# A change to a kernel

A Trainium2 kernel in Tile. Each change is traced through the code before it is run; then its result is given, and at the end why.

## The inputs

From the reference program:

~~~python
D_MODEL = 1024
BATCH = 1
SEQ = 512
DEPTH = 1
N_MEM = 256
RMS_EPS = 1e-6
GN_EPS = 1e-5
ATT_HEADS = 8
ATT_HEAD_DIM = 64
ATT_WIDTH = ATT_HEADS * ATT_HEAD_DIM
ROT_DIM = ATT_HEAD_DIM // 4
ROPE_THETA = 500000.0
DILATED_PATTERNS = ((128, 1), (512, 4), (2048, 16))
RET_HEADS = 4
RET_HEAD_DIM = 128
RET_WIDTH = RET_HEADS * RET_HEAD_DIM
RET_CHUNK = 128
RET_ROPE_THETA = 10000.0
MIX_WIDTH = ATT_WIDTH + RET_WIDTH
IN_PROJ_WIDTH = 3 * ATT_WIDTH + 4 * RET_WIDTH
XATT_HEADS = 4
XATT_HEAD_DIM = D_MODEL // XATT_HEADS
FFN_HIDDEN = -(-(8 * D_MODEL) // (3 * 256)) * 256
kernel_name = "hymba_dilated_retention_hybrid_layer"
_drawn_inputs = setup_inputs
def setup_inputs(seed: int = 0) -> dict:
    key = jax.random.key(seed)
    ks = jax.random.split(key, 20)
    def w(k, shape, fan_in):
        return jax.random.normal(k, shape, jnp.float32) * (fan_in ** -0.5)
    def gain(k, n):
        return 1.0 + 0.05 * jax.random.normal(k, (DEPTH, n), jnp.float32)
    return {
        "x": jax.random.normal(ks[0], (BATCH, SEQ, D_MODEL), jnp.float32),
        "mem": jax.random.normal(ks[1], (BATCH, N_MEM, D_MODEL), jnp.float32),
        "pre_mix_g": gain(ks[2], D_MODEL),
        "post_mix_g": gain(ks[3], D_MODEL),
        "w_in": w(ks[4], (DEPTH, D_MODEL, IN_PROJ_WIDTH), D_MODEL),
        "attn_gn_g": gain(ks[5], ATT_WIDTH),
        "ret_gn_g": gain(ks[6], RET_WIDTH),
        "w_out": w(ks[7], (DEPTH, MIX_WIDTH, D_MODEL), MIX_WIDTH),
        "pre_mem_g": gain(ks[8], D_MODEL),
        "post_mem_g": gain(ks[9], D_MODEL),
        "mem_norm_g": gain(ks[10], D_MODEL),
        "w_q_mem": w(ks[11], (DEPTH, D_MODEL, D_MODEL), D_MODEL),
        "w_kv_mem": w(ks[12], (DEPTH, D_MODEL, 2 * D_MODEL), D_MODEL),
        "w_o_mem": w(ks[13], (DEPTH, D_MODEL, D_MODEL), D_MODEL),
        "pre_ffn_g": gain(ks[14], D_MODEL),
        "post_ffn_g": gain(ks[15], D_MODEL),
        "w_gate_up": w(ks[16], (DEPTH, D_MODEL, 2 * FFN_HIDDEN), D_MODEL),
        "w_down": w(ks[17], (DEPTH, FFN_HIDDEN, D_MODEL), FFN_HIDDEN),
    }
def setup_inputs(seed=0):
    import zlib
    import numpy as np
    out = dict(_drawn_inputs(seed))
    spreads = {}
    factors = {'ret_gn_g': 2.731}
    for name, (base, spread) in spreads.items():
        noise = np.random.default_rng([zlib.crc32(name.encode()), seed]).standard_normal(out[name].shape)
        drawn = base * np.exp(spread * noise) if base else spread * noise
        out[name] = __import__('jax').numpy.asarray(drawn.astype(out[name].dtype))
    for name, factor in factors.items():
        out[name] = (out[name] * factor).astype(out[name].dtype)
    return out
~~~

## The kernel

This version passes the check below.

~~~python
import math
from contextlib import ExitStack
import numpy as np
import concourse.bass as bass
import concourse.tile as tile
from concourse import mybir
from concourse.masks import make_identity
from concourse._compat import with_exitstack
F32 = mybir.dt.float32
F32R = mybir.dt.float32r
BF16 = mybir.dt.bfloat16
I32 = mybir.dt.int32
AF = mybir.ActivationFunctionType
ALU = mybir.AluOpType
AX = mybir.AxisListType
P = 128
D = 1024
S = 512
NM = 256
KT = D // P
TB = S // P
AH, AD = 8, 64
RH, RD = 4, 128
ROT = 16
XH, XD = 4, 256
FF = 2816
FT = FF // P
EPS = 1e-6
GN_EPS = 1e-5
PATTERNS = ((128, 1), (512, 4), (2048, 16))
NEG = -1.0e30
@with_exitstack
def hybrid_layer(ctx, tc, t, out):
    nc = tc.nc
    cp = ctx.enter_context(tc.tile_pool(name="cp", bufs=1))
    up = ctx.enter_context(tc.tile_pool(name="up", bufs=20))
    rawp = ctx.enter_context(tc.tile_pool(name="rawp", bufs=2))
    wk = ctx.enter_context(tc.tile_pool(name="wk", bufs=6))
    sm = ctx.enter_context(tc.tile_pool(name="sm", bufs=4))
    psp = ctx.enter_context(tc.tile_pool(name="psp", bufs=8, space=bass.MemoryType.PSUM))
    cnt = [0]
    def uname(p):
        cnt[0] += 1
        return f"{p}{cnt[0]}"
    def bank(name):
        return psp.tile([P, 512], F32, tag="ps", name=uname(name))
    def unit(name, dt=F32):
        return up.tile([P, 2048], dt, tag="u", name=uname(name))
    def pair(name):
        return unit(name + "h", F32R), unit(name + "l", F32R)
    def work(name):
        return wk.tile([P, 512], F32, tag="w2k", name=uname(name))
    def row(name):
        return wk.tile([P, D], F32, tag="w4k", name=uname(name), bufs=2)
    def junk():
        return wk.tile([P, D], BF16, tag="junk", name=uname("junk"), bufs=1)
    def small(shape, name):
        big = math.prod(shape[1:]) > 8
        return sm.tile(shape, F32, tag="big" if big else "tiny", name=uname(name), bufs=2 if big else 32)
    def cut(pr, *idx):
        return pr[0][idx], pr[1][idx]
    def part(pr, c0, n):
        return pr[0][:, c0:c0 + n], pr[1][:, c0:c0 + n]
    def mm3(o, sta, mov, start, stop):
        (sh, sl), (mh, ml) = sta, mov
        nc.tensor.matmul(o, lhsT=sh, rhs=mh, start=start, stop=False)
        nc.tensor.matmul(o, lhsT=sh, rhs=ml, start=False, stop=False)
        nc.tensor.matmul(o, lhsT=sl, rhs=mh, start=False, stop=stop)
    def split(src, hi, lo, scale=None):
        if scale is None:
            nc.scalar.copy(hi, src)
            nc.vector.tensor_sub(lo, src, hi.bitcast(F32))
        else:
            nc.scalar.mul(hi, src, scale)
            nc.vector.scalar_tensor_tensor(lo, src, scale, hi.bitcast(F32), op0=ALU.mult, op1=ALU.subtract)
    chunks = [(name, i) for name, idx in (
        ("w_in", range(14)), ("w_kv", range(8)), ("w_out", (2, 3, 0, 1)), ("w_q", range(4)), ("w_o", range(4)),
        ("w_gu", range(FT)), ("w_dn", range(FT // 2))) for i in idx]
    loaded, fetched = {}, {}
    def fetch(key):
        fetched[key] = raw = rawp.tile([P, 2048], F32, tag="raw", name=uname("raw"))
        nc.sync.dma_start(raw, t[key[0]][key[1]])
    raws, was, sums, wbs = {}, {}, {}, {}
    def blocks_fetch(f):
        chunks.remove(("w_gu", f))
        raws[f] = rawp.tile([P, 2048], F32, tag="raw", name=uname("raw"))
        nc.sync.dma_start(raws[f], t["w_gu"][f])
    def blocks_sum(f, names):
        if f not in sums:
            sums[f] = unit("sums")
        a11, a12, a22, a21 = (raws[f][:, i * 512:(i + 1) * 512] for i in range(4))
        s2, s4, s1, s3 = (sums[f][:, i * 512:(i + 1) * 512] for i in range(4))
        for name in names:
            e = nc.gpsimd if name in ('s3', 's4') else nc.vector
            if name == "s1":
                e.tensor_add(s1, a21, a22)
            else:
                e.tensor_sub(*{"s2": (s2, s1, a11), "s3": (s3, a11, a21), "s4": (s4, a12, s2)}[name])
    def blocks_a(f, n=1536, m=768):
        w = was[f] = pair("wa")
        for c0 in range(0, n, m):
            c = slice(c0, c0 + m)
            nc.scalar.copy(w[0][:, c], raws[f][:, c])
        for c0 in range(0, n, m):
            c = slice(c0, c0 + m)
            nc.scalar.mul(w[1][:, c], w[0][:, c].bitcast(F32), -1.0)
        nc.gpsimd.dma_start(w[1][:, :n], t["w_gu"][f][:, :n], accum_op=ALU.add)
    def blocks_b(f, i):
        if f not in wbs:
            wbs[f] = pair("wb")
        split(sums[f][:, i * 1024:(i + 1) * 1024], *part(wbs[f], i * 1024, 1024))
    def load(pieces=1, swap=False):
        key = chunks.pop(0)
        src = t[key[0]][key[1]]
        raw = fetched.pop(key, None)
        w = pair("w")
        if raw is None:
            raw = rawp.tile([P, 2048], F32, tag="raw", name=uname("raw"))
            n = 2048 // pieces
            for i in range(pieces):
                c = slice(i * n, (i + 1) * n)
                nc.sync.dma_start(raw[:, c], src[:, c])
        n = 2048 // max(2, pieces)
        for i in range(max(2, pieces)):
            c = slice(i * n, (i + 1) * n)
            if swap and i == 0:
                nc.vector.tensor_copy(w[0][:, c], raw[:, c])
                nc.vector.tensor_sub(w[1][:, c], raw[:, c], w[0][:, c].bitcast(F32))
            else:
                split(raw[:, c], w[0][:, c], w[1][:, c])
        loaded[key] = w
    def take(name, i, ahead=2):
        while (name, i) not in loaded:
            load()
        while chunks and len(loaded) - 1 < ahead:
            load()
        return loaded.pop((name, i))
    def ahead(name, i):
        while (name, i) in chunks:
            load()
    def rsqrt(v, n, name, e=None):
        e = e or nc.vector
        y = small([P, n], name + "y")
        w = small([P, n], name + "w")
        if n == 1:
            nv = small([P, 1], name + "n")
            e.tensor_scalar(y.bitcast(I32), v.bitcast(I32), -0.5, 1597463007.0, op0=ALU.mult, op1=ALU.add)
            e.tensor_scalar_mul(nv, v, -0.5)
            for _ in range(3):
                e.tensor_scalar(w, y, y, nv, op0=ALU.mult, op1=ALU.mult)
                e.tensor_scalar(y, w, 1.5, y, op0=ALU.add, op1=ALU.mult)
            return y
        nc.vector.tensor_scalar(y.bitcast(I32), v.bitcast(I32), -0.5, 1597463007.0, op0=ALU.mult, op1=ALU.add)
        for _ in range(3):
            nc.vector.tensor_mul(w, y, y)
            nc.vector.scalar_tensor_tensor(w, w, -0.5, v, op0=ALU.mult, op1=ALU.mult)
            nc.vector.scalar_tensor_tensor(y, w, 1.5, y, op0=ALU.add, op1=ALU.mult)
        return y
    def row_rstd(rows, n, width, name, eps=EPS, e=None):
        ss = small([P, n], name + "s")
        for i, r in enumerate(rows):
            nc.scalar.activation(junk()[:, :width], r, AF.Square, accum_out=ss[:, i:i + 1])
        v = small([P, n], name + "v")
        (e or nc.vector).tensor_scalar(v, ss, 1.0 / width, eps, op0=ALU.mult, op1=ALU.add)
        return rsqrt(v, n, name, e)
    def load_rows(name):
        x = [unit("x") for _ in range(2)]
        for i in range(2):
            nc.sync.dma_start(x[i].rearrange("p (b d) -> p b d", b=2),
                              t["x"][i * 256:(i + 1) * 256, :].rearrange("(b p) d -> p b d", p=P))
        return [x[b // 2][:, (b % 2) * D:(b % 2 + 1) * D] for b in range(TB)]
    def load_gains(*names):
        u = unit("g")
        out = []
        for i, name in enumerate(names):
            src = t[name]
            out.append(u[:, i * D:(i + 1) * D])
            nc.sync.dma_start(out[-1], bass.AP(tensor=src.tensor, offset=src.offset, ap=[[0, P], [1, D]]))
        return out
    def bcast_row(col, n, dst):
        ps = bank("bc")
        for b in range(n):
            dg = wk.tile([P, P], F32, tag="diag", name=uname("diag"), bufs=1)
            nc.vector.tensor_scalar_mul(dg, ident, col[:, b:b + 1])
            nc.tensor.matmul(ps[:, b * P:(b + 1) * P], lhsT=ones, rhs=dg, start=True, stop=True)
        nc.vector.tensor_copy(dst, ps[:, :n * P])
    gT = cp.tile([P, 3, KT], F32, name="gT")
    nc.scalar.dma_start(gT, t["gT"])
    hT = [pair("hT") for _ in range(2)]
    def hx(k, c0, n):
        return part(hT[k // 4], (k % 4) * S + c0, n)
    def load_xT(k, between=None):
        raw = work("xraw")
        nc.sync.dma_start(raw, t["xT"][:, k, :])
        if between:
            between()
        split(raw, *hx(k, 0, S), gT[:, 0, k:k + 1])
    ident = cp.tile([P, P], F32, name="ident")
    ones = cp.tile([P, P], F32, name="ones")
    nc.gpsimd.memset(ones, 1.0)
    make_identity(nc, ident)
    nc.scalar.mul(junk()[:, :1], ones[:, :1], ones[:, :1])
    load_xT(0, lambda: load(4, True))
    load_xT(1)
    load_xT(2)
    load_xT(3)
    load(2)
    for k in range(4, KT):
        load_xT(k)
    load()
    x = load_rows("x")
    load()
    w_rqk = [take("w_in", i, 0) for i in range(4)]
    rope = unit("rope").rearrange("p (c s) -> p c s", c=4)
    nc.sync.dma_start(rope, t["rope"])
    warm = bank("warm")
    for _ in range(10):
        nc.tensor.matmul(warm[:, :P], lhsT=ones, rhs=ones, start=True, stop=True)
    rqT, rkT = unit("rqT"), unit("rkT")
    pss = [bank("rqk") for _ in range(8)]
    def rqk(f, k):
        w = w_rqk[k // 2]
        mm3(pss[f], part(w, (k % 2) * D + f * P, P), hx(k, 0, S), k == 0, k == KT - 1)
    for k in range(4):
        for f in range(8):
            rqk(f, k)
    w_rqk[0] = w_rqk[1] = None
    ahead("w_in", 5)
    rstd0 = row_rstd(x, TB, D, "r0")
    rbc = None
    for f in range(8):
        for k in range(4, KT):
            rqk(f, k)
        ps = pss[f]
        if rbc is None:
            sc = work("sc")
            nc.scalar.copy(sc, ps)
            ps = sc
            pss[0] = None
            rbc = work("rbc")
            bcast_row(rstd0, TB, rbc)
            for i in range(4):
                nc.gpsimd.tensor_mul(rope[:, i, :], rope[:, i, :], rbc)
        dst = (rqT if f % 2 == 0 else rkT)[:, (f // 2) * S:(f // 2 + 1) * S]
        t1, t2 = work("t1"), work("t2")
        nc.vector.tensor_mul(t1, ps, rope[:, 0, :])
        nc.vector.tensor_mul(t2[0:64], ps[64:128], rope[64:128, 1, :])
        nc.vector.tensor_mul(t2[64:128], ps[0:64], rope[0:64, 1, :])
        nc.gpsimd.tensor_add(dst, t1, t2)
    w_rqk.clear()
    def tok_proj(c0, name, evict):
        ws = []
        def one(b):
            if b == 0:
                ws[:] = [take("w_in", c0, 1), take("w_in", c0 + 1, 2)]
            ps = bank(name)
            for k in range(KT):
                mm3(ps, hx(k, b * P, P), part(ws[k // 4], (k % 4) * 512, 512), k == 0, k == KT - 1)
            if b == TB - 1:
                ws.clear()
            evict(b, ps)
        return [lambda b=b: one(b) for b in range(TB)]
    rv, rg = unit("rv"), unit("rg")
    def evict_rv(b, ps):
        nc.scalar.mul(rv[:, b * 512:(b + 1) * 512], ps, rstd0[:, b:b + 1])
    def evict_rg(b, ps):
        nc.scalar.activation(rg[:, b * 512:(b + 1) * 512], ps, AF.Silu, scale=rstd0[:, b:b + 1])
    for f in tok_proj(4, "rv", evict_rv):
        f()
    rtab = unit("rtab")
    nc.sync.dma_start(rtab[:, :2 * 512], t["rtab"])
    decay, xi = (rtab[:, i * 512:(i + 1) * 512].rearrange("p (h s) -> p h s", h=RH) for i in range(2))
    zeta = cp.tile([P, RH], F32, name="zeta")
    nc.sync.dma_start(zeta, t["zeta"])
    lmask = cp.tile([P, S], F32, name="lmask")
    nc.sync.dma_start(lmask, t["lmask"])
    rgs = tok_proj(6, "rg", evict_rg)
    for f in rgs[:2]:
        f()
    yT = {}
    def yx(k, c0, n):
        return part(yT[k // 4], (k % 4) * S + c0, n)
    def y_transposed(src, k):
        if k // 4 not in yT:
            yT[k // 4] = pair("yT")
        ps = bank("yt")
        for b in range(TB):
            c = b * 512 + (k % 4) * P
            nc.tensor.transpose(ps[:, b * P:(b + 1) * P], src[:, c:c + P], ident)
        split(ps, *yx(k, 0, S), gT[:, 2, k:k + 1])
    off = [0, 512, 1024, 896]
    inn, key, state = {}, {}, {}
    def ret_inner(h):
        u = unit("ret")
        inn[h] = u
        ps, kt = bank("inn"), bank("kt")
        for c in range(TB):
            s0 = slice(h * S + c * P, h * S + (c + 1) * P)
            nc.tensor.matmul(ps[:, c * P:(c + 1) * P], lhsT=rkT[:, s0], rhs=rqT[:, s0], start=True, stop=True)
        for c in range(TB - 1):
            nc.tensor.transpose(kt[:, c * P:(c + 1) * P], rkT[:, h * S + c * P:h * S + (c + 1) * P], ident)
        nc.vector.tensor_mul(u[:, :512].rearrange("p (c s) -> p c s", c=TB), ps.rearrange("p (c s) -> p c s", c=TB),
                             decay[:, h, None, :].to_broadcast([P, TB, P]))
        nc.scalar.mul(u[:, 512:896], kt[:, :384], zeta[:, h:h + 1])
        nc.gpsimd.tensor_mul(u[:, 896:1280].rearrange("p (c s) -> p c s", c=TB - 1),
                             rqT[:, h * S + P:(h + 1) * S].rearrange("p (c s) -> p c s", c=TB - 1),
                             xi[:, h, None, :].to_broadcast([P, TB - 1, P]))
    def ret_state(h):
        u = inn[h]
        ps = bank("rs")
        for c in range(TB - 1):
            nc.tensor.matmul(ps[:, c * P:(c + 1) * P], lhsT=u[:, 512 + c * P:512 + (c + 1) * P],
                             rhs=rv[:, c * 512 + h * RD:c * 512 + (h + 1) * RD], start=True, stop=True)
        r = u[:, 1280:1664]
        nc.scalar.copy(r[:, :P], ps[:, :P])
        gamma = math.exp(P * math.log(1.0 - 2.0 ** (-5.0 - h)))
        for c in range(1, TB - 1):
            nc.vector.scalar_tensor_tensor(r[:, c * P:(c + 1) * P], r[:, (c - 1) * P:c * P], gamma,
                                           ps[:, c * P:(c + 1) * P], op0=ALU.mult, op1=ALU.add)
    def ret_outer(h):
        ro = bank("ro")
        u = inn.pop(h)
        st = small([P, TB, 6], "rst")
        mv = small([P, TB, 2], "rmv")
        for b in range(TB):
            o = ro[:, b * P:(b + 1) * P]
            nc.tensor.matmul(o, lhsT=u[:, b * P:(b + 1) * P], rhs=rv[:, b * 512 + h * RD:b * 512 + (h + 1) * RD],
                             start=True, stop=b == 0)
            if b:
                nc.tensor.matmul(o, lhsT=u[:, 896 + (b - 1) * P:896 + b * P], rhs=u[:, 1280 + (b - 1) * P:1280 + b * P],
                                 start=False, stop=True)
        for b in range(TB):
            nc.vector.bn_stats(st[:, b, :], ro[:, b * P:(b + 1) * P])
        for b in range(TB):
            nc.vector.bn_aggr(mv[:, b, :], st[:, b, :])
        v = small([P, TB], "rvv")
        nc.vector.tensor_scalar(v, mv[:, :, 1], GN_EPS, None, op0=ALU.add)
        rs = rsqrt(v, TB, "rr")
        z = work("rz")
        nb = small([P, TB], "rnb")
        nc.gpsimd.tensor_mul(nb, mv[:, :, 0], rs)
        nc.gpsimd.tensor_scalar_mul(nb, nb, -1.0)
        for b in range(TB):
            nc.scalar.activation(z[:, b * P:(b + 1) * P], ro[:, b * P:(b + 1) * P], AF.Identity,
                                 bias=nb[:, b:b + 1], scale=rs[:, b:b + 1])
        rgh = rg.rearrange("p (b h d) -> p b h d", b=TB, h=RH)[:, :, h, :]
        nc.gpsimd.tensor_mul(rgh, z.rearrange("p (b d) -> p b d", b=TB), rgh)
    def ret_out(h):
        y_transposed(rg, 4 + h)
    qk = [unit("qk", F32R) for _ in range(4)]
    kl = [unit("kl", F32R) for _ in range(2)]
    av = unit("av")
    ha, hb = slice(0, 64), slice(64, 128)
    def split_q(f, v):
        for i, (h, g) in enumerate(((ha, hb), (hb, ha))):
            o = qk[f][:, i * S:(i + 1) * S]
            nc.scalar.copy(o[h], v[h])
            nc.vector.tensor_sub(o[g], v[h], o[h].bitcast(F32))
    def split_k(f, v):
        for i, (h, g) in enumerate(((ha, hb), (hb, ha))):
            o = qk[f][:, (2 + i) * S:(3 + i) * S]
            nc.scalar.copy(o[h], v[h])
            lo = kl[f // 2][:, (f % 2 * 2 + i) * S:(f % 2 * 2 + i + 1) * S]
            nc.vector.tensor_sub(lo[h], v[h], o[h].bitcast(F32))
            nc.scalar.copy(o[g], o[h].bitcast(F32))
            nc.gpsimd.dma_start(lo[g], lo[h])
    hr = ROT // 2
    swap = [*range(hr, ROT), *range(hr), *range(ROT, 32)]
    late = []
    def flush():
        while late:
            fn, f, v = late.pop()
            fn(f, v)
    def head_proj(c0, store, name):
        ws = {}
        def one(f):
            if f % 2 == 0:
                ws[0] = take("w_in", c0 + f // 2)
            w = ws[0]
            ps = bank(name)
            for k in range(KT):
                mm3(ps, part(w, k * 256 + (f % 2) * P, P), hx(k, 0, S), k == 0, k == KT - 1)
            t1, t2 = work("t1"), work("t2")
            nc.vector.tensor_mul(t1, ps, rope[:, 2, :])
            nc.vector.stream_shuffle(t2, ps, swap)
            e = nc.vector if f == 3 else nc.gpsimd
            e.tensor_mul(t2, t2, rope[:, 3, :])
            e.tensor_add(t1, t1, t2)
            flush()
            late.append((store, f, t1))
        return [lambda f=f: one(f) for f in range(4)]
    def evict_av(b, ps):
        nc.scalar.mul(av[:, b * 512:(b + 1) * 512], ps, rstd0[:, b:b + 1])
    scale = AD ** -0.5
    poff = [512 + 384, 1024, 512, 0]
    sbank = [(2, 0), (2, 256), (1, 0), (0, 0)]
    pts, pTs, oTb, lsum = {}, {}, {}, {}
    ya = unit("ya")
    def att_scores(h):
        pr, hh = h // 2, h % 2
        k0 = (pr % 2 * 2 + hh) * S
        if hh == 0:
            lsum[pr] = small([P, TB, 2], "al")
        l = lsum[pr]
        pt = unit("p")
        mx = small([P, TB], "amx")
        nm = small([P, TB], "anm")
        bk = [bank("s") for _ in range(3)]
        for qb in (3, 2, 0, 1):
            n = (qb + 1) * P
            nn = max(n, 256)
            c = qk[pr][:, hh * S + qb * P:hh * S + (qb + 1) * P]
            ps = bk[sbank[qb][0]][:, sbank[qb][1]:sbank[qb][1] + nn]
            nc.tensor.matmul(ps, lhsT=c, rhs=qk[pr][:, (2 + hh) * S:(2 + hh) * S + nn], start=True, stop=False)
            nc.tensor.matmul(ps, lhsT=c, rhs=kl[pr // 2][:, k0:k0 + nn], start=False, stop=True)
        for qb in (3, 2, 0, 1):
            n = (qb + 1) * P
            ps = bk[sbank[qb][0]][:, sbank[qb][1]:sbank[qb][1] + n]
            nc.vector.tensor_tensor_reduce(pt[:, poff[qb]:poff[qb] + n], ps, lmask[:, S - n:S], scale,
                                           -3.0e38, ALU.add, ALU.max, mx[:, qb:qb + 1])
        nc.vector.tensor_scalar_mul(nm, mx, -1.0)
        for qb in (3, 2, 0, 1):
            c = slice(poff[qb], poff[qb] + (qb + 1) * P)
            nc.scalar.activation(pt[:, c], pt[:, c], AF.Exp, bias=nm[:, qb:qb + 1], scale=1.0,
                                 accum_out=l[:, qb, hh:hh + 1])
        pts[h] = pt
    def att_transposes(h):
        pt = pts.pop(h)
        u = unit("pT")
        bk = [bank("ptr") for _ in range(3)]
        for kb in (0, 1, 3, 2):
            ps = bk[off[kb] // 512]
            for qb in range(kb, TB):
                o = off[kb] % 512 + (qb - kb) * P
                nc.tensor.transpose(ps[:, o:o + P], pt[:, poff[qb] + kb * P:poff[qb] + (kb + 1) * P], ident)
        nc.scalar.copy(u[:, 0:512], bk[0])
        nc.vector.tensor_copy(u[:, 512:1024], bk[1])
        nc.scalar.copy(u[:, 1024:1280], bk[2][:, :256])
        pTs[h] = u
    def att_values(h):
        pr, hh = h // 2, h % 2
        rows = slice(hh * 64, hh * 64 + 64)
        if hh == 0:
            oTb[pr] = bank("oT")
        u = pTs.pop(h)
        for kb in range(TB):
            nc.tensor.matmul(oTb[pr][rows, kb * P:S], lhsT=av[:, kb * 512 + h * AD:kb * 512 + (h + 1) * AD],
                             rhs=u[:, off[kb]:off[kb] + S - kb * P], start=kb == 0, stop=kb == TB - 1)
        if hh == 1:
            ot = work("ot")
            nc.scalar.copy(ot, oTb.pop(pr))
            oTb[pr] = ot
    def att_norm(pr):
        ot = oTb.pop(pr)
        l = lsum.pop(pr)
        ps = bank("otr")
        for b in range(TB):
            nc.tensor.transpose(ps[:, b * P:(b + 1) * P], ot[:, b * P:(b + 1) * P], ident)
        sq = work("sq")
        nc.scalar.activation(sq, ps, AF.Square)
        ss = small([P, TB, 2], "ass")
        nc.vector.tensor_reduce(ss, sq.rearrange("p (b h d) -> p b h d", b=TB, h=2), axis=AX.X, op=ALU.add)
        l2 = small([P, TB, 2], "al2")
        nc.vector.tensor_mul(l2, l, l)
        nc.vector.tensor_scalar_mul(l2, l2, EPS)
        v = small([P, TB * 2], "avv")
        nc.vector.scalar_tensor_tensor(v.rearrange("p (b h) -> p b h", b=TB), ss, 1.0 / AD, l2,
                                       op0=ALU.mult, op1=ALU.add)
        rs = rsqrt(v, TB * 2, "ar").rearrange("p (b h) -> p b h", b=TB)
        y = ya.rearrange("p (b q h d) -> p b q h d", b=TB, q=4, h=2)[:, :, pr]
        nc.vector.tensor_tensor(y,
                                ps.rearrange("p (b h d) -> p b h d", b=TB, h=2),
                                rs[:, :, :, None].to_broadcast([P, TB, 2, AD]), op=ALU.mult)
    def att_out(pr):
        y_transposed(ya, pr)
    mem = {}
    def mem_prepare():
        raw = rawp.tile([P, KT, NM], F32, tag="raw", name=uname("memTr"))
        nc.sync.dma_start(raw, t["memT"])
        m = pair("memT")
        for k in range(KT):
            split(raw[:, k, :], *part(m, k * NM, NM), gT[:, 1, k:k + 1])
        mem["T"] = m
        mem["k"], mem["v"] = pair("kT"), pair("vm")
    def mem_stats():
        mrow = rawp.tile([P, 2, D], F32, tag="raw", name=uname("mrow"))
        nc.sync.dma_start(mrow, t["mem"].rearrange("(b p) d -> p b d", p=P))
        mem["r"] = row_rstd([mrow[:, b, :] for b in range(2)], 2, D, "rm")
        mem["bc"] = cp.tile([P, NM], F32, name="mbc")
        bcast_row(mem["r"], 2, mem["bc"])
    def mem_keys(f):
        if f % 2 == 0:
            mem["w"] = take("w_kv", f // 2, 1)
        ps = bank("mk")
        for k in range(KT):
            mm3(ps[:, :NM], part(mem["w"], k * 256 + (f % 2) * P, P), part(mem["T"], k * NM, NM), k == 0, k == KT - 1)
        kf = work("kf")
        nc.vector.tensor_mul(kf[:, :NM], ps[:, :NM], mem["bc"])
        hi, lo = part(mem["k"], f * NM, NM)
        nc.scalar.copy(hi, kf[:, :NM])
        nc.gpsimd.tensor_sub(lo, kf[:, :NM], hi.bitcast(F32))
    def mem_values(c, b):
        if b == 0:
            mem["w"] = [take("w_kv", 4 + 2 * c + i, i) for i in range(2)]
        ps = bank("mv")
        for k in range(KT):
            mm3(ps, part(mem["T"], k * NM + b * P, P), part(mem["w"][k // 4], (k % 4) * 512, 512), k == 0, k == KT - 1)
        vf = work("vf")
        nc.scalar.mul(vf, ps, mem["r"][:, b:b + 1])
        hi, lo = part(mem["v"], b * D + c * 512, 512)
        nc.scalar.copy(hi, vf)
        nc.gpsimd.tensor_sub(lo, vf, hi.bitcast(F32))
    aq = head_proj(8, split_q, "aq")
    ak = head_proj(10, split_k, "ak")
    ret_inner(0)
    rgs[2]()
    ret_inner(1)
    ret_state(0)
    rgs[3]()
    mem_stats()
    rest = aq + ak
    for step in ((ret_outer, 0), None, (ret_state, 1), (ret_inner, 2), None, (ret_outer, 1), (ret_state, 2), None,
                 (ret_inner, 3), (ret_outer, 2), None, (ret_state, 3), None, (ret_outer, 3)):
        if step:
            step[0](step[1])
        else:
            rest.pop(0)()
    avs = tok_proj(12, "av", evict_av)
    rest[0]()
    rest[1]()
    att_scores(0)
    rest[2]()
    att_scores(1)
    mem_prepare()
    avs[0]()
    flush()
    avs[1]()
    att_transposes(0)
    avs[2]()
    avs[3]()
    fill = [lambda f=f: mem_keys(f) for f in range(8)] + [lambda c=c, b=b: mem_values(c, b) for c in range(2) for b in range(2)]
    def filler(n=1):
        for _ in range(n):
            if fill:
                fill.pop(0)()
    for i in range(AH):
        if i > 1:
            att_transposes(i)
        if i:
            filler()
        if i % 2 == 0 and i >= 2:
            att_norm(i // 2 - 1)
        if i + 2 < AH:
            att_scores(i + 2)
        if i == 0:
            att_transposes(1)
        if i % 3 == 2:
            filler()
        att_values(i)
    x = load_rows("x")
    g1, g2 = load_gains("post_mix_g", "pre_mem_g")
    ret_out(0)
    att_norm(3)
    ret_out(1)
    filler()
    ret_out(2)
    ret_out(3)
    for p in range(3):
        att_out(p)
    ahead("w_out", 2)
    filler(9)
    att_out(3)
    w_out = {c: take("w_out", c, 0) for c in (2, 3, 0, 1)}
    def root(ss, v0, v):
        y, w = small([P, 1], "ey"), small([P, 1], "ew")
        nc.scalar.activation(y, ss, AF.Abs_reciprocal_sqrt, bias=v0, scale=1.0 / D)
        nv = small([P, 1], "en")
        nc.vector.tensor_scalar_mul(nv, v, -0.5)
        nc.vector.tensor_scalar(w, y, y, nv, op0=ALU.mult, op1=ALU.mult)
        nc.vector.tensor_scalar(y, w, 1.5, y, op0=ALU.add, op1=ALU.mult)
        return y
    def residual(pss, b, g, e=None, cuts=((0, 512), (512, 512)), last=False):
        e = e or nc.vector
        ss = small([P, len(cuts)], "ps")
        z = row("z")
        v = small([P, 1], "pv")
        if last:
            nc.scalar.activation(junk()[:, :1], ones[:, :1], AF.Abs_reciprocal_sqrt)
        for i, (c0, n) in enumerate(cuts):
            c = slice(c0, c0 + n)
            ps = pss[c0 // 512][:, c0 % 512:c0 % 512 + n]
            nc.scalar.activation(junk()[:, :n], ps, AF.Square, accum_out=ss[:, i:i + 1])
            if last and i:
                v0, v = v, small([P, 1], "pv")
                e.tensor_scalar(v, ss[:, i:i + 1], 1.0 / D, v0, op0=ALU.mult, op1=ALU.add)
                rs = root(ss[:, i:i + 1], v0, v)
            nc.vector.tensor_mul(z[:, c], ps, g[:, c])
            if not (last and i):
                e.tensor_scalar(v, ss[:, i:i + 1], 1.0 / D, v if i else EPS, op0=ALU.mult, op1=ALU.add)
        if not last:
            rs = rsqrt(v, 1, "pr", e)
        for c0, n in cuts:
            c = slice(c0, c0 + n)
            nc.vector.scalar_tensor_tensor(x[b][:, c], z[:, c], rs, x[b][:, c], op0=ALU.mult, op1=ALU.add)
    def normed(b, g, e=None):
        rs = row_rstd([x[b]], 1, D, "nr", e=e)
        h = row("h")
        nc.vector.scalar_tensor_tensor(h, x[b], rs, g, op0=ALU.mult, op1=ALU.mult)
        return h
    def transposed(src, dst, nt, c0):
        for half in range(2):
            ps = bank("tp")
            for j in range(4):
                k = half * 4 + j
                nc.tensor.transpose(ps[:, j * P:(j + 1) * P], src[:, k * P:(k + 1) * P], ident)
            d = [a.rearrange("p (k s) -> p k s", s=nt)[:, half * 4:half * 4 + 4, c0:c0 + P] for a in dst(half)]
            split(ps.rearrange("p (k s) -> p k s", k=4), *d)
    order = (4, 5, 6, 7, 0, 1, 2, 3)
    def out_proj(bs, lhs, ws, ks, name, outer, mid=None):
        pss = {b: [bank(name) for _ in range(2)] for b in bs}
        def one(b, n, i):
            k = ks[i]
            mm3(pss[b][n], lhs(k, b), part(ws[k // 2], (k % 2) * D + n * 512, 512), i == 0, i == KT - 1)
        for c in range(outer):
            for b in bs:
                for n in range(2):
                    for i in (2 * c, 2 * c + 1):
                        one(b, n, i)
        for b in bs:
            for n in range(2):
                if mid and (b, n) == (bs[-1], 1 if len(bs) == 1 else 0):
                    mid()
                for i in range(2 * outer, KT):
                    one(b, n, i)
        return pss
    def y_lhs(k, b):
        return yx(k, b * P, P)
    HT = 2
    h2 = {}
    def mix_half(hf, mid=None):
        bs = (2 * hf, 2 * hf + 1)
        pss = out_proj(bs, y_lhs, w_out, order, "o1", 2, mid)
        hs = []
        for b in bs:
            e = nc.gpsimd if b == 3 else nc.vector
            residual(pss[b], b, g1, e)
            hs.append(normed(b, g2, e))
        return hs
    def to_half(hs, hf, store):
        p = pair("hh")
        for i, h in enumerate(hs):
            transposed(h, lambda half: p, 256, i * P)
        store[hf] = p
    hs0 = mix_half(0)
    hs1 = mix_half(1, lambda: to_half(hs0, 0, h2))
    w_out.clear()
    wq = [take("w_q", c, 0) for c in range(4)]
    qT, pT, oT = {}, {}, {}
    def query(hf, f):
        if f == 0:
            qT[hf] = pair("qT")
        ps = bank("q")
        for k in range(KT):
            mm3(ps[:, :256], part(wq[f // 2], k * 256 + (f % 2) * P, P), part(h2[hf], k * 256, 256), k == 0, k == KT - 1)
        split(ps[:, :256], *part(qT[hf], f * 256, 256))
    xs = XD ** -0.5
    pms = {}
    def x_scores(b):
        hf, c0 = b // 2, (b % 2) * P
        pm = row("pm")
        l = small([P, XH], "xl")
        mx = small([P, XH], "xm")
        nm = small([P, XH], "xn")
        rl = small([P, XH], "xr")
        kT = mem["k"]
        for hp in range(2):
            ps = bank("xs")
            for h in (2 * hp, 2 * hp + 1):
                for d in range(2):
                    f = 2 * h + d
                    mm3(ps[:, (h % 2) * NM:(h % 2 + 1) * NM], part(qT[hf], f * 256 + c0, P), part(kT, f * NM, NM),
                        d == 0, d == 1)
            c = slice(2 * hp, 2 * hp + 2)
            nc.vector.tensor_reduce(mx[:, c], ps.rearrange("p (h m) -> p h m", h=2), axis=AX.X, op=ALU.max)
            nc.vector.tensor_scalar_mul(nm[:, c], mx[:, c], -xs)
            for h in (2 * hp, 2 * hp + 1):
                nc.scalar.activation(pm[:, h * NM:(h + 1) * NM], ps[:, (h % 2) * NM:(h % 2 + 1) * NM], AF.Exp,
                                     bias=nm[:, h:h + 1], scale=xs, accum_out=l[:, h:h + 1])
            nc.vector.reciprocal(rl[:, c], l[:, c])
            for h in (2 * hp, 2 * hp + 1):
                m = slice(h * NM, (h + 1) * NM)
                nc.vector.tensor_scalar_mul(pm[:, m], pm[:, m], rl[:, h:h + 1])
        pms[b] = pm
    def x_transposes(b):
        hf = b // 2
        if b % 2 == 0:
            pT[hf] = pair("xpT")
        transposed(pms.pop(b), lambda half: pT[hf], 256, (b % 2) * P)
    def x_values(hf):
        oT[hf] = pair("oTx")
        v = mem["v"]
        for f in range(8):
            h = f // 2
            ps = bank("xo")
            for m in range(2):
                mm3(ps[:, :256], part(v, m * D + f * P, P), part(pT[hf], (2 * h + m) * 256, 256), m == 0, m == 1)
            split(ps[:, :256], *part(oT[hf], f * 256, 256))
        del pT[hf]
    def o_lhs(k, b):
        return part(oT[b // 2], k * 256 + (b % 2) * P, P)
    for f in range(8):
        query(0, f)
    to_half(hs1, 1, h2)
    for f in range(4):
        query(1, f)
    x_scores(0)
    query(1, 4)
    query(1, 5)
    x_scores(1)
    query(1, 6)
    query(1, 7)
    h2.clear()
    wo = [take("w_o", c, 0) for c in range(4)]
    g3, g4 = load_gains("post_mem_g", "pre_ffn_g")
    x_transposes(0)
    x_scores(2)
    x_transposes(1)
    x_scores(3)
    x_values(0)
    x_transposes(2)
    nat = tuple(range(KT))
    bx, braw = {}, unit("braw").rearrange("p (i k s) -> p i k s", i=2, k=4)
    def bview(name, c0):
        if name not in bx:
            bx[name] = unit("b" + name, F32R)
        v = bx[name].rearrange("p (i k s) -> p i k s", i=2, k=4)
        return v[:, 0, :, c0:c0 + P], v[:, 1, :, c0:c0 + P]
    def mem_block(b, mid=None):
        pss = out_proj((b,), o_lhs, wo, nat, "o2", 0, mid)[b]
        with tc.high_priority(600):
            residual(pss, b, g3, nc.vector)
            return normed(b, g4, nc.vector)
    def to_b(h, b, e=nc.vector):
        c0 = (b % 2) * P
        pv = []
        for half in range(2):
            ps = bank("tp")
            for j in range(4):
                k = half * 4 + j
                nc.tensor.transpose(ps[:, j * P:(j + 1) * P], h[:, k * P:(k + 1) * P], ident)
            pv.append(ps.rearrange("p (k s) -> p k s", k=4))
            if b < 2:
                split(pv[half], *bview(("B11", "B21")[half], c0))
                nc.scalar.copy(braw[:, half, :, c0:c0 + P], pv[half])
        if b < 2:
            return
        tt = unit("t")
        t1, t2, t3, t4 = (tt[:, i * 512:(i + 1) * 512].rearrange("p (k s) -> p k s", k=4) for i in range(4))
        if e is nc.gpsimd:
            for i in range(2):
                v = work("b12").rearrange("p (k s) -> p k s", k=4)
                nc.scalar.copy(v, pv[i])
                pv[i] = v
            b12 = pv[0]
        for i in range(2):
            hi, lo = bview(("B12", "B22")[i], c0)
            nc.scalar.copy(hi, pv[i])
            e.tensor_sub(lo, pv[i], hi.bitcast(F32))
        if e is not nc.gpsimd:
            b12 = work("b12").rearrange("p (k s) -> p k s", k=4)
            nc.scalar.copy(b12, pv[0])
        e.tensor_sub(t1, pv[0], braw[:, 0, :, c0:c0 + P])
        e.tensor_sub(t2, pv[1], t1)
        e.tensor_sub(t3, pv[1], b12)
        nc.gpsimd.tensor_sub(t4, braw[:, 1, :, c0:c0 + P], t2)
        return lambda: [split(v, *bview(n, c0)) for v, n in ((t2, "T2"), (t1, "T1"), (t4, "T4"), (t3, "T3"))]
    h = mem_block(0, lambda: x_transposes(3))
    x_values(1)
    ha = mem_block(1)
    to_b(h, 0)
    hb = mem_block(2)
    to_b(ha, 1)
    hc = mem_block(3)
    ad = tc.dram_tile([P, FT * S], F32, name="ad")
    prods = {1: (0, 0, "B11"), 2: (0, 512, "B21"), 4: (0, 1024, "T4"), 5: (1, 1024, "T1"),
             6: (1, 0, "T2"), 7: (1, 1536, "T3"), 3: (1, 512, "B22")}
    H = S // 2
    def product(i, w, ps):
        u, c0, name = prods[i]
        for k in range(4):
            x_ = bx[name][:, k * H:(k + 1) * H], bx[name][:, 1024 + k * H:1024 + (k + 1) * H]
            mm3(ps, part(w[u], c0 + k * P, P), x_, k == 0, k == 3)
    ffn = {}
    def ffn_p12(f):
        w, p = (was[f], wbs[f]), bank("p")
        product(1, w, p[:, :H])
        product(2, w, p[:, H:])
        ffn[f] = w, p, work("s1"), work("c"), work("u")
    def ffn_c1(f):
        w, p, s1, c, u = ffn[f]
        nc.scalar.copy(s1[:, :H], p[:, :H])
    def ffn_c11(f):
        w, p, s1, c, u = ffn[f]
        nc.vector.tensor_add(c[:, :H], s1[:, :H], p[:, H:])
    def ffn_done(f):
        w, p, s1, c, u, r = ffn[f]
        nc.vector.tensor_add(c[:, H:], c[:, H:], r[:, H:])
        nc.scalar.activation(c, c, AF.Silu)
    def keep(f, v):
        nc.sync.dma_start(ad[:, f * S:(f + 1) * S], v)
    def ffn_mult(f):
        c, u = ffn.pop(f)[3:5]
        nc.vector.tensor_mul(c, c, u)
        keep(f, c)
    def step(f):
        nxt = f + 1 < FT
        two = f + 2 < FT
        ffn_p12(f)
        w, p, s1, c, u = ffn[f]
        if f + 3 < FT:
            blocks_fetch(f + 3)
        else:
            fetch(("w_dn", f + 3 - FT))
        if f > PRE:
            ffn_done(f - 1)
        if two:
            blocks_sum(f + 2, ("s3", "s1", "s2"))
        ffn_c1(f)
        if f > PRE:
            ffn_mult(f - 1)
        if nxt:
            blocks_b(f + 1, 1)
        else:
            load()
        ffn_c11(f)
        q, r = bank("q2"), bank("r")
        ffn[f] += (r,)
        product(4, w, q[:, :H])
        product(6, w, r[:, :H])
        if two:
            blocks_sum(f + 2, ("s4",))
        if nxt:
            blocks_b(f + 1, 0)
        if two:
            blocks_a(f + 2)
        nc.vector.tensor_add(s1[:, H:], s1[:, :H], r[:, :H])
        product(5, w, q[:, H:])
        nc.vector.tensor_add(c[:, H:], s1[:, H:], q[:, H:])
        product(7, w, p[:, :H])
        nc.vector.tensor_add(s1[:, :H], s1[:, H:], p[:, :H])
        nc.vector.tensor_add(u.rearrange("p (i s) -> p i s", i=2), q.rearrange("p (i s) -> p i s", i=2),
                             s1[:, None, :H].to_broadcast([P, 2, H]))
        product(3, w, r[:, H:])
        for d in (raws, was, sums, wbs):
            d.pop(f, None)
    PRE = 2
    def plain(f, j, n, ps):
        for i, (c0, name) in enumerate(((0, "B1%d"), (512, "B2%d")) if j == 0 else ((1536, "B1%d"), (1024, "B2%d"))):
            v = bx[name % (n + 1)]
            for k in range(4):
                mm3(ps[:, n * H:(n + 1) * H], part(was[f], c0 + k * P, P),
                    (v[:, k * H:(k + 1) * H], v[:, 1024 + k * H:1024 + (k + 1) * H]), i == k == 0, i == 1 and k == 3)
    pg = {f: (bank("g"), bank("u")) for f in range(PRE)}
    for f in range(PRE):
        blocks_fetch(f)
        blocks_a(f, 2048, 512)
    blocks_fetch(2)
    for f in range(PRE):
        for j in range(2):
            plain(f, j, 0, pg[f][j])
        if f == 0:
            late_splits = [to_b(hb, 2, nc.gpsimd)]
    late_splits.append(to_b(hc, 3))
    blocks_a(2)
    blocks_sum(2, ("s3", "s1", "s2", "s4"))
    blocks_fetch(3)
    for f in range(PRE):
        for j in range(2):
            plain(f, j, 1, pg[f][j])
        if f == 0:
            for e in late_splits:
                e()
            late_splits.clear()
        del was[f], raws[f]
        sg = work("sg")
        nc.scalar.activation(sg, pg[f][0], AF.Silu)
        nc.vector.tensor_mul(sg, sg, pg[f][1])
        keep(f, sg)
        blocks_b(2, 1 - f)
    pg.clear()
    del bx["B12"]
    blocks_a(3)
    blocks_sum(3, ("s3", "s1", "s2", "s4"))
    blocks_fetch(4)
    xd = tc.dram_tile([S, D], F32, name="xd")
    for b in range(TB):
        nc.sync.dma_start(xd[b * P:(b + 1) * P, :], x[b])
    aT = {}
    def split_a(i):
        hi, lo = pair("a")
        n = min(4, FT - 4 * i)
        v = unit("af")
        nc.sync.dma_start(v[:, :n * S], ad[:, 4 * i * S:(4 * i + n) * S])
        for j in range(n):
            c = slice(j * S, (j + 1) * S)
            nc.scalar.copy(hi[:, c], v[:, c])
            nc.gpsimd.tensor_sub(lo[:, c], v[:, c], hi[:, c].bitcast(F32))
        aT[i] = hi, lo
    with tc.manual_schedule():
        for f in range(PRE, FT):
            step(f)
            if f == FT - 2:
                split_a(0)
        ffn_done(FT - 1)
        ffn_mult(FT - 1)
    pss = [[bank("dn") for _ in range(2)] for _ in range(TB)]
    NL = 4
    halves = ((0, 512), (512, 512))
    cuts = [halves] * TB
    def down(b, c0, n, k, w):
        mm3(pss[b][c0 // 512][:, c0 % 512:c0 % 512 + n], part(aT[k // 4], (k % 4) * S + b * P, P),
            part(w, (k % 2) * D + c0, n), k == 0, k == FT - 1)
    for c in range(FT // 2 - NL):
        if c % 2 == 0:
            split_a(c // 2 + 1)
        w = take("w_dn", c)
        for b in range(TB):
            for c0, n in cuts[b]:
                for k in (2 * c, 2 * c + 1):
                    down(b, c0, n, k, w)
    x = [unit("x") for _ in range(2)]
    for i in range(2):
        nc.sync.dma_start(x[i].rearrange("p (b d) -> p b d", b=2), xd[i * 256:(i + 1) * 256, :].rearrange("(b p) d -> p b d", p=P))
    x = [x[b // 2][:, (b % 2) * D:(b % 2 + 1) * D] for b in range(TB)]
    g5, = load_gains("post_ffn_g")
    for i in range((FT + 3) // 4):
        if i not in aT:
            split_a(i)
    ws = [take("w_dn", c, 0) for c in range(FT // 2 - NL, FT // 2)]
    for b in range(TB):
        for c0, n in cuts[b]:
            for k in range(FT - 2 * NL, FT):
                down(b, c0, n, k, ws[k // 2 - (FT // 2 - NL)])
        residual(pss[b], b, g5, cuts=cuts[b], last=b == TB - 1)
        for i, (c0, n) in enumerate(cuts[b]):
            (nc.sync, nc.scalar)[i % 2].dma_start(out[b * P:(b + 1) * P, c0:c0 + n], x[b][:, c0:c0 + n])
def _constants():
    f = np.float32
    pos = np.arange(S).astype(f)
    def table(dim, theta):
        inv = (f(theta) ** (-(np.arange(0, dim, 2).astype(f) / f(dim)))).astype(f)
        ang = pos[:, None] * inv[None, :]
        return np.cos(ang).astype(f), np.sin(ang).astype(f)
    rope = np.zeros((P, 4, S), f)
    cos, sin = table(RD, 10000.0)
    rope[:64, 0], rope[64:, 0] = cos.T, cos.T
    rope[:64, 1], rope[64:, 1] = sin.T, -sin.T
    cos, sin = table(ROT, 500000.0)
    rope[:, 2] = 1.0
    for r in (0, 64):
        rope[r:r + 8, 2], rope[r + 8:r + 16, 2] = cos.T, cos.T
        rope[r:r + 8, 3], rope[r + 8:r + 16, 3] = -sin.T, sin.T
    log_g = np.log(f(1.0) - f(2.0) ** (f(-5.0) - np.arange(RH, dtype=f))).astype(f)
    n = np.arange(P, dtype=f)
    rel = n[None, None, :] - n[:, None, None]
    decay = np.where(rel >= 0, np.exp(log_g[None, :, None] * np.maximum(rel, 0)), 0) * RD ** -0.5
    xi = np.broadcast_to(np.exp(log_g[:, None] * (n + 1)), (P, RH, P))
    rtab = np.concatenate([decay.reshape(P, -1), xi.reshape(P, -1)], axis=1)
    zeta = np.exp(log_g[None, :] * (P - 1 - n[:, None])) * RD ** -0.5
    d = np.arange(P)[:, None] + (S - P) - np.arange(S)[None, :]
    cnt = sum(((d >= 0) & (d <= w) & (d % r == 0)).astype(np.int64) for w, r in PATTERNS)
    lmask = np.where(cnt > 0, np.log(np.maximum(cnt, 1)) / AD ** -0.5, NEG)
    return {"rope": rope, "rtab": np.ascontiguousarray(rtab, f), "zeta": np.ascontiguousarray(zeta, f), "lmask": np.ascontiguousarray(lmask, f)}
def _layout(inp):
    a = {k: np.asarray(v) for k, v in inp.items()}
    def cols(w, c0):
        return w[:, c0:c0 + 256].reshape(KT, P, 256).transpose(1, 0, 2).reshape(P, 2048)
    def blocks(w, ca, cb):
        g, u = w[:, ca:ca + P].reshape(2, 4, P, P), w[:, cb:cb + P].reshape(2, 4, P, P)
        return np.stack([g[0], g[1], u[1], u[0]]).reshape(16, P, P).transpose(1, 0, 2).reshape(P, 2048)
    def wide(w, c0, half):
        return w[half * 512:(half + 1) * 512, c0:c0 + 512].reshape(4, P, 512).transpose(1, 0, 2).reshape(P, 2048)
    def rows(w):
        n = w.shape[0] // 256
        return w.reshape(n, 2, P, w.shape[1]).transpose(0, 2, 1, 3).reshape(n, P, 2048)
    wi = a["w_in"][0]
    rqk = np.concatenate([wi[:, c0 + h * P:c0 + (h + 1) * P] for h in range(RH) for c0 in (1536, 2048)], axis=1)
    w_in = list(rows(rqk))
    for c0 in (2560, 3072):
        w_in += [wide(wi, c0, 0), wide(wi, c0, 1)]
    for c0 in (0, 512):
        w_in += [cols(wi, c0), cols(wi, c0 + 256)]
    w_in += [wide(wi, 1024, 0), wide(wi, 1024, 1)]
    kv = a["w_kv_mem"][0]
    w_kv = [cols(kv, 256 * c) for c in range(4)]
    for c0 in (1024, 1536):
        w_kv += [wide(kv, c0, 0), wide(kv, c0, 1)]
    gu = a["w_gate_up"][0]
    w_gu = [blocks(gu, f * P, FF + f * P) for f in range(FT)]
    x = a["x"][0]
    mem = a["mem"][0]
    gT = np.stack([a["pre_mix_g"][0], a["mem_norm_g"][0],
                   np.concatenate([a["attn_gn_g"][0], a["ret_gn_g"][0]])])
    return {
        "x": x, "xT": x.T.reshape(KT, P, S).transpose(1, 0, 2),
        "mem": mem, "memT": mem.T.reshape(KT, P, NM).transpose(1, 0, 2),
        "gT": gT.reshape(3, KT, P).transpose(2, 0, 1),
        "w_in": np.stack(w_in), "w_kv": np.stack(w_kv), "w_out": rows(a["w_out"][0]),
        "w_q": np.stack([cols(a["w_q_mem"][0], 256 * c) for c in range(4)]), "w_o": rows(a["w_o_mem"][0]),
        "w_gu": np.stack(w_gu), "w_dn": rows(a["w_down"][0]),
        "post_mix_g": a["post_mix_g"], "pre_mem_g": a["pre_mem_g"], "post_mem_g": a["post_mem_g"],
        "pre_ffn_g": a["pre_ffn_g"], "post_ffn_g": a["post_ffn_g"],
    }
def kernel(**inputs):
    import concourse.bacc as _bacc
    import concourse.tile as _tile
    from concourse.bass_utils import run_bass_kernel_spmd as _run
    nc = _bacc.Bacc("TRN2", target_bir_lowering=False, num_devices=1)
    arrays, aps = {}, {}
    for name, v in {**_layout(inputs), **_constants()}.items():
        v = np.ascontiguousarray(v)
        arrays[f"in_{name}"] = v
        aps[name] = nc.dram_tensor(f"in_{name}", v.shape, mybir.dt.from_np(v.dtype), kind="ExternalInput").ap()
    out = nc.dram_tensor("out_0", (S, D), F32, kind="ExternalOutput").ap()
    with _tile.TileContext(nc) as tc:
        hybrid_layer(tc, aps, out)
    r = _run(nc, [arrays], core_ids=[0])
    return r.results[0]["out_0"].reshape(1, S, D)
~~~

## The check

Each version is built for the chip and then run in the instruction-level simulator with its race detector on. The run must end, and the outputs must be finite and agree with the reference within bounds. A version can fail by a data race, a semaphore race, a deadlock, NaN or inf, wrong values, a read of memory that it has not written, or a refusal by the build. The simulator fills memory that was never written with NaN and refuses most reads of bytes that still belong to an earlier tile. Tile gives a tile its slot at its first write; tiles of one tag take their slots in the order in which the code first writes them, while other ready work may be reordered; a deadlock over slots is found when the kernel is built.

## Change 1, to the kernel above

~~~diff
--- before.py
+++ after.py
@@ -528,15 +528,15 @@
     avs = tok_proj(12, "av", evict_av)
     rest[0]()
     rest[1]()
+    rest[2]()
     att_scores(0)
-    rest[2]()
-    att_scores(1)
     mem_prepare()
     avs[0]()
     flush()
     avs[1]()
+    att_scores(1)
+    avs[2]()
     att_transposes(0)
-    avs[2]()
     avs[3]()
     fill = [lambda f=f: mem_keys(f) for f in range(8)] + [lambda c=c, b=b: mem_values(c, b) for c in range(2) for b in range(2)]
     def filler(n=1):
@@ -830,9 +830,9 @@
             ffn_mult(f - 1)
         if nxt:
             blocks_b(f + 1, 1)
-        else:
+        ffn_c11(f)
+        if not nxt:
             load()
-        ffn_c11(f)
         q, r = bank("q2"), bank("r")
         ffn[f] += (r,)
         product(4, w, q[:, :H])
@@ -853,7 +853,7 @@
         product(3, w, r[:, H:])
         for d in (raws, was, sums, wbs):
             d.pop(f, None)
-    PRE = 2
+    PRE = 3
     def plain(f, j, n, ps):
         for i, (c0, name) in enumerate(((0, "B1%d"), (512, "B2%d")) if j == 0 else ((1536, "B1%d"), (1024, "B2%d"))):
             v = bx[name % (n + 1)]
@@ -864,16 +864,16 @@
     for f in range(PRE):
         blocks_fetch(f)
         blocks_a(f, 2048, 512)
-    blocks_fetch(2)
+    blocks_fetch(PRE)
     for f in range(PRE):
         for j in range(2):
             plain(f, j, 0, pg[f][j])
         if f == 0:
             late_splits = [to_b(hb, 2, nc.gpsimd)]
     late_splits.append(to_b(hc, 3))
-    blocks_a(2)
-    blocks_sum(2, ("s3", "s1", "s2", "s4"))
-    blocks_fetch(3)
+    blocks_a(PRE)
+    blocks_sum(PRE, ("s3", "s1", "s2", "s4"))
+    blocks_fetch(PRE + 1)
     for f in range(PRE):
         for j in range(2):
             plain(f, j, 1, pg[f][j])
@@ -886,12 +886,13 @@
         nc.scalar.activation(sg, pg[f][0], AF.Silu)
         nc.vector.tensor_mul(sg, sg, pg[f][1])
         keep(f, sg)
-        blocks_b(2, 1 - f)
+        if f:
+            blocks_b(PRE, 2 - f)
     pg.clear()
     del bx["B12"]
-    blocks_a(3)
-    blocks_sum(3, ("s3", "s1", "s2", "s4"))
-    blocks_fetch(4)
+    blocks_a(PRE + 1)
+    blocks_sum(PRE + 1, ("s3", "s1", "s2", "s4"))
+    blocks_fetch(PRE + 2)
     xd = tc.dram_tile([S, D], F32, name="xd")
     for b in range(TB):
         nc.sync.dma_start(xd[b * P:(b + 1) * P, :], x[b])
~~~

### Trace

1. The diff, in order.
 - Hunk 1: `rest[2]()` moves ahead of `att_scores(0)`. `att_scores(1)` moves from before `mem_prepare()` to after `avs[1]()`. `avs[2]()` moves ahead of `att_transposes(0)`. It touches tag "ps" (8 banks) and tag "u" (20 slots).
 - Hunk 2: in `step`, the last trip's `load()` moves behind `ffn_c11(f)`. It touches tags "u", "raw" and "w2k".
 - Hunk 3: `PRE` goes from 2 to 3, so `pg` has 6 banks and there are three plain weight pairs.
 - Hunks 4 and 5: fetch, sum and split indices become `PRE`, `PRE + 1`, `PRE + 2`, and `blocks_b(PRE, 2 - f)` runs for f = 1, 2.

2. Hunk 1, names and data. The 14-entry step list has five `None`, so `rest` holds ak1, ak2, ak3. `att_scores(0)` and `(1)` read `qk[0]` and `kl[0]`. Their K half is stored by the flush inside ak1, ahead of both. ak3 flushes `split_k` for f = 2, and the later `flush()` does f = 3, which only heads 6 and 7 read. `lsum[0]` is still made at h = 0. The data is in order.

3. Hunk 1, "u" slots. Which units are live when `avs[0]` begins?
 - `hT`: 4, read until `avs[3]`.
 - `rg`: 1, read by `ret_out`.
 - `qk`: 4, and `kl`: 2.
 - Chunks w_in 12 and 13: `take("w_in", 11)` ran with ahead 2 and left both loaded, 4 units.
 That makes 15. `rope` and w_in 11 end with ak3. `rqT`, `rkT`, `rv` and `rtab` end with the retention steps.

4. Then, in new code order: p0 (16) and the memT pair (18). In `avs[0]`, `take("w_in", 12, 1)` finds two loaded and loads nothing. `take("w_in", 13, 2)` finds one loaded, so it loads w_kv 0 and w_kv 1. w_kv 0 brings the count to 20. w_kv 1 needs slots 21 and 22. Next first writes in the tag: `av` (by `evict_av` of `avs[0]`), then p1, then pT0.

5. Is a demand above 20 fatal by itself? The old order also exceeds 20: 15, p0, p1 and memT make 19, so w_kv 0 cannot get both of its units. That version passes, so a release must come from work needing no new unit. The PE work of `avs[0..3]` and `att_transposes(0)` writes only PSUM. When `avs[3]` is finished, `hT` and w_in 12, 13 give back 8 units, and finished transposes give back p0.

6. Bank cost of that route in the old order. The s banks of heads 0 and 1 are evicted into p0 and p1, which already have slots. While `av` has no slot, av0 and av1 hold 2 banks, ptr 3, av2 and av3 2: 7 of 8. All of it fits, the units come free, w_kv 0 and 1 get slots, and the chain goes on. This agrees with the passing code.

7. The same route in the new order. First writes of tag "ps" after the s banks of head 0 are: av0, av1, three s banks of head 1, av2, three ptr banks, av3. What can empty each of them?
 - av0, av1, av2: `nc.scalar.mul(av[:, ...], ps, ...)` needs the slot of `av`, which stands behind w_kv 1 in tag "u".
 - The three s banks of head 1: `nc.vector.tensor_tensor_reduce(pt[:, ...], ps, ...)` writes p1, which now stands behind `av`.
 - ptr: `nc.scalar.copy(u[:, 0:512], bk[0])` and its neighbours write pT0, behind p1.
 None can be emptied until w_kv 1 has slots.

8. The banks counted: av0, av1 = 2; s = 5; av2 = 6; the first two ptr banks = 8. The third ptr bank (kb = 2, `off` 1024) has none, and av3 follows it in the tag.
 So `att_transposes(0)` cannot finish and p0 stays live. `avs[3]` cannot start, so `hT` and w_in 12, 13 stay live. No other unit ends: `rg`, `qk`, `kl`, memT and w_kv 0 all have later readers. w_kv 1 waits for a unit held by p0, `hT` or w_in 12/13. Those wait for a bank. The banks wait for `av` or p1, which wait for w_kv 1. The cycle is closed.

9. Can reordering open it? Could head 1's scores be evicted earlier? p1's first write may not precede `av`'s in its tag, nor `av`'s precede w_kv 1's. Could av3 take the eighth bank before ptr? It comes after ptr in tag "ps". Nothing in the printed lines frees a bank. As the Trainium skill's PSUM page states, there are 8 banks per partition, and `bufs=8` already uses all of them.

10. Hunk 2. At f = 21, `fetch(("w_dn", 2))` on sync waits for the raw of w_dn 0, which `load()` frees. Does `ffn_c11(21)` now need something behind that fetch? It writes `c` of f = 21. Of six "w2k" slots only c20 waits for its `keep` behind the fetch; s1, c and u of f = 19 are free, `keep(19)` having been issued in step 20. `load()` therefore still runs.

11. Hunks 3 to 5. `pg` takes 6 banks and the tp banks 2, which free themselves into `bx`, `braw`, work tiles and t tiles: 8. Units after `to_b(hc, 3)`: x 2, B11 and B21 2, was 6, B12 and B22 2, t 2 = 14. `blocks_a(3)` and sums make 17. was[0] ends, 15. The four T tiles make 19, within 20. Indices: f = 1 writes half 1 of `wbs[3]`, f = 2 half 0. `step(3)` finds was 3 and 4, sums 4, and raws 5, and fetches 6. `f > PRE` skips f = 3. Columns 0 to 2 of `ad` come from `keep`. These hunks hold together.

12. Weighing. Hunks 2 to 5 close. Hunk 1 puts p1 behind `av` in the unit order while head 1's three score banks are held, raising the blocked demand from 7 banks to 9. That cycle rests on slot counts and first-write order rather than timing, so the build should find a slot deadlock. The residual doubt is a miscount of one or two live units.

Verdict before the run: it deadlocks (chance of passing: 14 in 100).

### Result

The version deadlocked.

~~~text
DeadlockException: Deadlock detected!
Tile wl220_1394 (needed by I-1398, InstTensorTensor from kernel.py::72) is waiting for a slot of tag 'u' of pool 'up' (bufs=20); all of that tag's slots are held by hTh1_75, hTh3_77, hTl2_76, hTl4_78, kl102_687, kl103_688, memTh210_1363, memTl211_1364, p203_1338, qk100_685, qk101_686, qk99_684, rg78_488, wh176_1128, wh193_1251, wh216_1385, wh219_1393, wl177_1129, wl194_1252, wl217_1386.
Tile raw302_1890 (needed by I-1891, InstDMACopy from kernel.py::122) is waiting for a slot of tag 'raw' of pool 'rawp' (bufs=2); all of that tag's slots are held by raw221_1395, raw279_1756.
Tile ptr234_1513 (needed by I-1522, InstMatmult from kernel.py::435) is waiting for a slot of tag 'ps' of pool 'psp' (bufs=8); all of that tag's slots are held by av222_1401, av223_1435, av230_1484, ptr232_1511, ptr233_1512, s227_1464, s228_1465, s229_1466.
If the tiles on a line above must be live at the same time, raise bufs= for their tag or give some of them another tag.
  line 1026, in kernel: with _tile.TileContext(nc) as tc:
~~~

## Trying a fix

Steps 7 and 8 found this: `wl220_1394` is w_kv 1's low half, and `ptr234_1513` the third transpose bank, ahead of av3. `avs[3]` must get its bank before `att_transposes(0)`, so that `hT` ends; `att_scores(1)` then keeps its new place.

~~~diff
--- before.py
+++ after.py
@@ -537,6 +537,6 @@
     att_scores(1)
     avs[2]()
+    avs[3]()
     att_transposes(0)
-    avs[3]()
     fill = [lambda f=f: mem_keys(f) for f in range(8)] + [lambda c=c, b=b: mem_values(c, b) for c in range(2) for b in range(2)]
     def filler(n=1):
~~~

While `av` waits, av0, av1, three score banks, av2 and av3 hold 7 of 8 banks, so `avs[3]` can finish. `hT` and w_in 12 and 13 then return 8 units, enough for `wl220_1394`, `av`, p1 and pT0. The loop's order is untouched. The remaining risk is a fault hidden in the `PRE = 3` part, where six `pg` banks leave two for transposes and `braw` adds a unit; those counts still appear to fit. Chance of passing: 86 in 100.

The patched version passed the check.

The run confirms that the reordered calls build and pass; the patched version was not run on a chip. The patch cures the fault. It gives up `avs[3]()` standing behind `att_transposes(0)`, but keeps `rest[2]()` early and `att_scores(1)` late. Moving `att_scores(1)` ahead of `avs[0]()` would also cure it by the count (not run), but takes back more. Hunks 2 to 5 passed together, so none is proven alone.

## Why change 1 failed

The rule that decides the case: a held bank that an instruction evicts into a pool tile comes free only if that tile has a slot or can get one, and slots are given at first write, in code order within a tag. It comes from the check's description and the two `bufs` counts. Before the change, head 1's `pt` took its slot ahead of `av`, so its score banks emptied and `avs[3]` still found a bank.

On a chip. The build stops while the instructions are being ordered, so no program exists and nothing reaches a chip.

The trace in hindsight. The forecast before the first run was right. Steps 7 and 8 decided it, and their bank list matches the printed holders.

Step 8 is false in "No other unit ends: `rg`, `qk`, `kl`...": `qk[0]` has no reader after head 1's scores. The message lists only three `qk` tiles, with `wh219` as a holder, so one unit is missing, not two; step 4's "slots 21 and 22" misses the same release.

Step 5 is false in "w_kv 0 cannot get both of its units": with `qk[0]` released after `att_scores(1)`, the old order has 18 held, so both fit at 20, and only the next pair waits (a count, not run). The bank argument of step 6 stands.

Step 12 is false in "from 7 banks to 9": the 7 of step 6 include av3, and three score banks more make 10, which is also the length of step 7's list. With 8 banks the conclusion is the same.

The patched version keeps the `load()` hunk and the `PRE = 3` hunks, so its pass agrees with the conclusions of steps 10 and 11.

To carry over. When calls are reordered in a kernel whose slots are nearly all held, list first writes per tag and find the banks whose evicting instruction writes a tile that stands behind the blocked one. Such banks are no fault in themselves, as `av` and p1 in the patched version show: check that enough banks remain beside them for the work whose end frees the blocked slot.
